# Hyena and mLSTM mixer layer with a mixture-of-experts feed-forward

A Trainium2 kernel in Tile, and a series of changes to it. Each change is traced through the code, then its result is given.

The kernel computes one layer: normalised projections feed a Hyena branch and an mLSTM branch, which are gated, merged and added to the residual rows kept in `acc_d`. A router then picks 128 rows per expert with sixteen rounds of `max` and `max_index`, all but the last with a `match_replace`. In the expert phase weight slabs arrive through 14 single-buffer `er` tags, are split into `hi` and `lo` pairs in five `eh`/`el` tags, and feed three-term matmuls on `T`; experts 0 to 14 are scatter-added into `acc_d`. Expert 15 is instead added in the tail by matmuls of the one-hot matrix `hot` with `yhl`, after which every row is RMS-normalised and stored. The tile framework derives all semaphores from tile accesses, and slot reuse waits for the earlier tile's accessors.

## The kernel

This version passes the check below. Parts that the changes do not touch are left out, as marked.

~~~python
import math
from contextlib import ExitStack
import numpy as np
import concourse.bass as bass
import concourse.tile as tile
from concourse import mybir
from concourse._compat import with_exitstack
F32 = mybir.dt.float32
F32R = mybir.dt.float32r
I32 = mybir.dt.int32
U32 = mybir.dt.uint32
BF16 = mybir.dt.bfloat16
AF = mybir.ActivationFunctionType
OP = mybir.AluOpType
AX = mybir.AxisListType
PSUM = bass.MemoryType.PSUM
DRAM = bass.MemoryType.DRAM
D = 1024
L = 1024
LC = 256
DH = 512
NE = 16
CAP = 128
DFF = 2048
EPS = 1e-6
MAGIC = 12582912.0
TWO_PI_A = 6.28125
TWO_PI_B = 2.0 * math.pi - 6.28125
QSCALE = 128.0 ** -0.5
NEG = -(2.0 ** 60)
C_ID = 0
C_MF = 128
C_MB = 256
C_DF = 384
C_DB = 394
C_SEL = 404
C_SELT = 408
C_END = 448
# ... lines 39 to 68 left out
def layer_kernel(ctx: ExitStack, tc: tile.TileContext, A: dict, out: bass.AP, dbg=None, stop=None):
    nc = tc.nc
    V, S, T, G, SY = nc.vector, nc.scalar, nc.tensor, nc.gpsimd, nc.sync
    A = dict(A)
    cp = ctx.enter_context(tc.tile_pool(name="const", bufs=1))
    wk = ctx.enter_context(tc.tile_pool(name="wk", bufs=2))
    pp = ctx.enter_context(tc.tile_pool(name="psum", bufs=8, space=PSUM))
    dr = ctx.enter_context(tc.tile_pool(name="dram", bufs=1, space=DRAM))
    def phase(st, name, side=None):
        pool = st.enter_context(tc.tile_pool(name=name, bufs=1, reuse_waits="tile", side=side))
        def alloc(shape, dt=F32, name=None, tag=None, bufs=1):
            return pool.tile(shape, dt, name=name, tag=tag or name, bufs=bufs)
        return alloc
    def ps(name="ps"):
        return pp.tile([128, 512], F32, name=name, tag="ps")
    def w2(shape, dt=F32, name="w"):
        return wk.tile(shape, dt, name=name, tag="w2", bufs=12)
    def sm(shape, name="sm"):
        return wk.tile(shape, F32, name=name, tag="sm", bufs=16)
    def sub_lo(lo, full, hi):
        V.tensor_tensor(lo, full, hi.bitcast(F32), op=OP.subtract)
    def split(hi, lo, src):
        S.copy(hi, src)
        sub_lo(lo, src, hi)
    def mm3(o, a, b, start, stop):
        T.matmul(o, a[0], b[0], start=start, stop=False)
        T.matmul(o, a[0], b[1], start=False, stop=False)
        T.matmul(o, a[1], b[0], start=False, stop=stop)
    def dump(name, ap):
        if dbg is not None and name in dbg:
            SY.dma_start(dbg[name], ap)
    def bcast_row(ap, n):
        return bass.AP(tensor=ap.tensor, offset=ap.offset, ap=[[0, 128], [1, n]])
    def flat(name):
        a = A[name]
        n = 1
        for s in a.shape:
            n *= s
        return bass.AP(tensor=a.tensor, offset=a.offset, ap=[[1, n]])
    def rows(name, off, n):
        f = flat(name)
        return bass.AP(tensor=f.tensor, offset=f.offset + off, ap=[[128, n], [1, 128]])
# ... lines 111 to 113 left out
    K_d = dr.tile([2, 4, 512, 512], F32, name="K_d")
    eo_d = dr.tile([2, 4, 4, 128, 2, 128], F32, name="eo_d")
    x2c_d = dr.tile([512, 1024], F32, name="x2c_d")
    o_d = dr.tile([512, 1024], F32, name="o_d")
    ga_d = dr.tile([1024, 1024], F32, name="ga_d")
    mb_d = dr.tile([1024, 1024], F32, name="mb_d")
    k_d = dr.tile([10, 128, 4, 128], F32, name="k_d")
    q_d = dr.tile([10, 128, 4, 128], F32, name="q_d")
    v_d = dr.tile([1280, 512], F32, name="v_d")
    xn_d = dr.tile([1024, 1024], F32, name="xn_d")
    acc_d = dr.tile([1024, 1024], F32, name="acc_d")
    cst = cp.tile([128, C_END], F32, name="cst")
# ... lines 126 to 140 left out
    colv = cp.tile([128, 192], F32, name="colv")
# ... lines 142 to 146 left out
    def col(i):
        return colv[:, i:i + 1]
    one_t = cp.tile([128, 1], F32, name="one_t")
    V.memset(one_t, 1.0)
    idr = cp.tile([128, 128], F32R, name="idr")
    V.tensor_copy(idr, ident)
    onesr = cp.tile([128, 128], F32R, name="onesr")
    V.memset(onesr.bitcast(F32), 1.0)
    s_pad = cp.tile([128, 8, 32], F32, name="s_pad")
# ... lines 156 to 162 left out
    ada_d = dr.tile([2, 6144], F32, name="ada_d")
    adac = cp.tile([128, 3, 4, 4, 2], F32, name="adac")
# ... lines 165 to 186 left out
    def ada_col(which, r):
        g, q0 = which // 2, 2 * (which % 2)
        return adac[:, g, q0:q0 + 2, :, r]
    filt = {}
    def sine(dst, src, b):
        a = w2([64, 512], name="sn_a")
        V.tensor_scalar(a, src, b, None, op0=OP.add)
        k = w2([64, 512], name="sn_k")
        V.tensor_scalar(k, a, 1.0 / (2.0 * math.pi), MAGIC, op0=OP.mult, op1=OP.add)
        V.tensor_scalar(k, k, -MAGIC, None, op0=OP.add)
        V.scalar_tensor_tensor(a, k, -TWO_PI_A, a, op0=OP.mult, op1=OP.add)
        V.scalar_tensor_tensor(a, k, -TWO_PI_B, a, op0=OP.mult, op1=OP.add)
        V.tensor_scalar(a, a, 3.1415925, -3.1415925, op0=OP.min, op1=OP.max)
        S.activation(dst, a, AF.Sin)
    def filter_mlp(alA, alB):
# ... lines 202 to 243 left out
        filt.update(hl=hl, whh=whh, wll=wll, skip=skip)
    def filter_tables(kind, al):
        th = []
        for i in range(2):
# ... lines 248 to 256 left out
        filt["tab", kind] = th
    def filter_taps(u, al):
        kind, o, hf = u
        sets = [[al([128, 4, 256], F32R, name="fs", tag="sset", bufs=8) for _ in range(2)] for _ in range(2)]
# ... lines 261 to 276 left out
    def filter_dft(u):
# ... lines 278 to 281 left out
        for mp in range(2):
# ... lines 283 to 304 left out
            for i in range(2):
                V.scalar_tensor_tensor(res[i], pv[1], sg[i], tmp, op0=OP.mult, op1=OP.add)
                G.dma_start(K_d[o, kind * 2 + i, mp * 256:(mp + 1) * 256, cs].rearrange("(m p) c -> p m c", p=128), res[i])
    def rsqrt(ss, n, inv):
        v = sm([128, n], name="rq_v")
        V.tensor_scalar(v, ss, inv, EPS, op0=OP.mult, op1=OP.add)
        r = sm([128, n], name="rq_r")
        S.activation(r, v, AF.Sqrt)
        V.reciprocal(r, r)
        V.tensor_tensor(v, v, r, op=OP.mult)
        V.tensor_tensor(v, v, r, op=OP.mult)
        V.tensor_scalar(v, v, -0.5, 1.5, op0=OP.mult, op1=OP.add)
        V.tensor_tensor(r, r, v, op=OP.mult)
        return r
    def rms_scale(xt, junk):
        ss = sm([128, 1], name="ss")
        S.activation(junk, xt, AF.Square, accum_out=ss)
        return rsqrt(ss, 1, 1.0 / D)
    def run(*gens):
        gens = [list(g) for g in gens]
        while gens:
            for g in list(gens):
                for _ in range(g[1]):
                    try:
                        next(g[0])
                    except StopIteration:
                        gens.remove(g)
                        break
# ... lines 333 to 356 left out
    AB = cp.tile([128, 2, 2, 8], F32, name="AB")
# ... lines 358 to 361 left out
    al1 = phase(sx1, "hx1", side="right")
    def normed_T(src, t0, n_tiles, r, hi_of, lo_of):
        n = n_tiles * 128
        xs = []
# ... lines 366 to 389 left out
    def hx_gen(th):
        return normed_T(x_d, th * 512, 4, 0, lambda k: hxt[th, 0, k // 4][:, k % 4], lambda k: hxt[th, 1, k // 4][:, k % 4])
# ... lines 392 to 407 left out
    def hx(k, o, n):
        th, o = o // 512, o % 512
        return hxt[th, 0, k // 4][:, k % 4, o:o + n], hxt[th, 1, k // 4][:, k % 4, o:o + n]
    p2 = ExitStack()
    al = phase(p2, "proj")
    def w4(shape, dt=F32, name="w4"):
        return al(shape, dt, name=name, tag="w4", bufs=4)
    def load_w(segs):
# ... lines 416 to 428 left out
        return hi, lo
    def proj_fm(w, j, dst, bias, n_tok, src, start=0):
        hi, lo = w
        for t0 in range(start, start + n_tok, 512):
            n = min(512, start + n_tok - t0)
            p = ps()
            for k in range(8):
                a = hi[k // 4][:, k % 4, j * 128:(j + 1) * 128], lo[k // 4][:, k % 4, j * 128:(j + 1) * 128]
                mm3(p[:, 0:n], a, src(k, t0, n), k == 0, k == 7)
            S.activation(dst[:, t0:t0 + n], p[:, 0:n], AF.Identity, bias=bias)
    def hcs(k, o, n):
        return hc[0][:, k, o:o + n], hc[1][:, k, o:o + n]
    def conv(dst, src, w3c, n_tok, rl):
        V.tensor_scalar(dst, src, w3c[1], None, op0=OP.mult)
        dv = dst.rearrange("p (r l) -> p r l", l=rl)
        sv = src.rearrange("p (r l) -> p r l", l=rl)
        V.scalar_tensor_tensor(dv[:, :, 1:], sv[:, :, :rl - 1], w3c[0], dv[:, :, 1:], op0=OP.mult, op1=OP.add)
        V.scalar_tensor_tensor(dv[:, :, :rl - 1], sv[:, :, 1:], w3c[2], dv[:, :, :rl - 1], op0=OP.mult, op1=OP.add)
    def mcv(j):
        return [col(c_mcv + i * 8 + j) for i in range(3)]
    def hcv(j):
        return [col(c_hcv + i * 12 + j) for i in range(3)]
    def to_chunks(dst_d, c0, j, cv, n_tok):
        G.dma_start(dst_d[c0:c0 + n_tok // 128, :, j, :].rearrange("c p t -> p c t"),
                    cv[:, 0:n_tok].rearrange("p (c t) -> p c t", t=128))
# ... lines 454 to 464 left out
    def block(b):
        while len(loaded) < min(b + 2, len(blocks)):
            loaded.append(load_w(blocks[len(loaded)]))
        return loaded[b]
# ... lines 469 to 486 left out
    def qk_tiles():
        for j in range(8):
            w = block(2 + j // 2)
            isk = j < 4
            for (n_tok, src, rl, c0) in (((256, hcs, 256, 0), (1024, hx, 64, 2)) if isk else ((1024, hx, 64, 2),)):
                pb = w4([128, 1024], name="pb")
                proj_fm(w, j % 2, pb, col(c_bin + (16 + j if isk else 8 + j)), n_tok, src)
                cv = w4([128, 1024], name="cv")
                conv(cv[:, 0:n_tok], pb[:, 0:n_tok], mcv(4 + j if isk else j - 4), n_tok, rl)
                S.activation(cv[:, 0:n_tok], cv[:, 0:n_tok], AF.Silu)
                to_chunks(k_d if isk else q_d, c0, j % 4, cv, n_tok)
            yield
    hs = [al1([128, 2, 512], name="hs", tag="xt", bufs=4) for _ in range(4)]
    def hsv(c):
        return hs[c // 2][:, c % 2, :].rearrange("p (h e) -> p h e", h=4)
    gate = {}
    def ml_gates():
# ... lines 504 to 512 left out
        for dr_ in range(2):
# ... lines 514 to 524 left out
            M = alm([40, 128], name=f"M{dr_}")
# ... lines 526 to 607 left out
    v4 = lambda t: t.rearrange("p (h e) -> p h e", h=4)
    def ml_step(dr_, c, last):
        cols, gHL, mHL, pHL = gate[dr_]
        dl = selr[:, 4 * c:4 * c + 4].unsqueeze(2).to_broadcast([104, 4, 128])
# ... lines 612 to 685 left out
    def mlstm():
        fo = list(range(10))
        bo = [1, 0] + list(range(9, 1, -1))
        for i in range(10):
            for dr_, c in ((0, fo[i]), (1, bo[i])):
                yield from ml_step(dr_, c, i == 9)
    def proj_half(w, j, t0, bias):
        hi, lo = w
        p = ps()
        for k in range(8):
            a = hi[k // 4][:, k % 4, j * 128:(j + 1) * 128], lo[k // 4][:, k % 4, j * 128:(j + 1) * 128]
            mm3(p, a, hx(k, t0, 512), k == 0, k == 7)
        t = w2([128, 512], name="sg")
        S.activation(t, p, AF.Sigmoid, bias=bias)
        return t
# ... lines 701 to 729 left out
                def post(eo=eo, part=j // 4, jc=j % 4):
                    for x_ in range(2):
                        p = ps()
                        ev = eo[:, x_].rearrange("p r i -> p (r i)")
                        for tt in range(4):
                            T.transpose(p[:, tt * 128:(tt + 1) * 128], ev[:, tt * 128:(tt + 1) * 128], ident)
                        st = w2([128, 4, 128], name="eost")
                        S.copy(st.rearrange("p a b -> p (a b)"), p)
                        G.dma_start(eo_d[part, jc, :, :, x_, :].rearrange("t p c -> p t c"), st)
# ... lines 739 to 741 left out
    def interleave(ga, gb, na, nb):
        done = 0
        for i in range(nb):
            next(gb)
            while done < na and done * nb < (i + 1) * na:
                next(ga)
                done += 1
    def ada_rest():
        for g in (1, 2):
            for _ in ada_group(g, lambda k: al1([128, 2048], name="wada", tag=("hch", "hcl")[k % 2])):
                yield
# ... lines 753 to 758 left out
    def rest_tile():
        next(rs_)
        yield
        next(rs_)
        yield
        next(rs_, None)
        next(ar, None)
        yield
# ... lines 767 to 818 left out
    def load_wml(b):
        raw = al([128, 4, 264], name="wraw", bufs=2)
        SY.dma_start(raw[:, :, 0:256], A["w_branch_ml"][0][:, b * 256:(b + 1) * 256].rearrange("(k p) n -> p k n", p=128))
        hi, lo = alw([128, 4, 256], F32R, name="wmh", bufs=2), alw([128, 4, 256], F32R, name="wml", bufs=2)
        split(hi, lo, raw[:, :, 0:256])
        wml.append((hi, lo))
# ... lines 825 to 838 left out
    def pair(t):
        return t.rearrange("p (x c) -> p x c", x=2)
    def hyena_data(cg):
        De = al1([128, 2, 2, 2, 128], F32R, name="De", tag="xt", bufs=4)
        Do = al1([128, 2, 2, 4, 128], F32R, name="Do", tag=("hch", "hcl")[cg % 2])
        return (De[:, 0], De[:, 1]), (Do[:, 0], Do[:, 1])
    def hyena_fill(De, Do, tt, src):
        if tt < 2:
            split(De[0][:, tt], De[1][:, tt], src)
        else:
            split(Do[0][:, tt - 2, 0:3:2], Do[1][:, tt - 2, 0:3:2], src)
            for d_ in Do:
                G.tensor_scalar(d_[:, tt - 2, 3:0:-2], d_[:, tt - 2, 0:3:2].bitcast(F32), -1.0, None, op0=OP.mult)
    hdat = {}
    def load_eo(cg):
        D_ = hyena_data(cg)
        for i in range(2):
            eo = w2([128, 2, 2, 128], name="heo")
            SY.dma_start(eo.rearrange("p t x c -> p t (x c)"), eo_d[0, cg, 2 * i:2 * i + 2].rearrange("t p x c -> p t (x c)"))
            for t in range(2):
                hyena_fill(*D_, 2 * i + t, eo[:, t])
        hdat[cg] = D_
    def load_xe(cg):
        xe = al1([128, 4, 2, 128], name="hxe", tag="xt", bufs=4)
        SY.dma_start(xe.rearrange("p t x c -> p t (x c)"), eo_d[1, cg].rearrange("t p x c -> p t (x c)"))
        hdat[cg, "x"] = xe
    pqh, pql = [], []
    def hyena_pre():
# ... lines 867 to 870 left out
        for m in range(4):
            ms_ = slice(m * 128, (m + 1) * 128)
            for i in range(2):
                raw = w2([128, 4, 128], name="pqraw")
                SY.dma_start(raw, A["pq"][i][:, ms_].rearrange("(j p) m -> p j m", p=128))
                split(pqh[i][:, :, ms_], pql[i][:, :, ms_], raw)
            yield
            if m == 1:
# ... lines 879 to 888 left out
    if stop == "mlstm":
        sx1.close()
        return
    late = phase(ctx, "late")
    pz, p3 = ExitStack(), ExitStack()
    alz = phase(pz, "z")
    zs = [alz([128, 2, 1024], F32R, name=f"z{i}") for i in range(4)]
    al = phase(p3, "hyena")
    def tab(which, odd, row, c0, c1):
        i = which ^ odd
        return pqh[i][:, row, c0:c1], pql[i][:, row, c0:c1]
    def hyena_group(cg):
        cs = slice(cg * 128, (cg + 1) * 128)
        De, Do = hdat[cg]
        for o in range(2):
            Yh = [al([128, 6, 128], F32R, name="Yh", bufs=8) for _ in range(4)]
            Yl = [al([128, 6, 128], F32R, name="Yl", bufs=8) for _ in range(4)]
            for mt in range(4):
                Kt = w2([128, 4, 128], name="Kt")
# ... lines 908 to 923 left out
                G.tensor_tensor(t1[:, 0], t1[:, 0], t2[:, 1], op=OP.add)
                V.tensor_tensor(t1[:, 1], t1[:, 1], t2[:, 0], op=OP.subtract)
                for y in (1, 0):
                    split(Yh[mt][:, 3 * y:3 * y + 2], Yl[mt][:, 3 * y:3 * y + 2], t1[:, y, ::-1])
                S.mul(Yh[mt][:, 2::3], Yh[mt][:, 0:4:3].bitcast(F32), -1.0)
                G.tensor_scalar(Yl[mt][:, 2::3], Yl[mt][:, 0:4:3].bitcast(F32), -1.0, None, op0=OP.mult)
            if o == 1:
                x2t = al([128, 1024], name="x2t", bufs=2)
                SY.dma_start(x2t, x2c_d[cs, :])
            yield
            if o == 0:
                xe = hdat[cg, "x"]
                De, Do = hyena_data(cg)
                for tt in range(4):
                    todd = tt // 2
                    pE = ps("hyE")[:, 0:256]
                    for mt in range(4):
# ... lines 941 to 945 left out
                        else:
                            m1, m2 = (tuple(Y[mt][:, 1::-1] for Y in (Yh, Yl)), tuple(Y[mt][:, 3:5] for Y in (Yh, Yl)))
                        mm3(pair(pE), tp_, m1, mt == 0, False)
                        mm3(pair(pE), tq_, m2, False, mt == 3)
                    pv = pair(pE)
                    a1 = w2([128, 2, 2, 128], name="ga1")
# ... lines 952 to 956 left out
            else:
                pE, pO = ps("hyE"), ps("hyO")
                for mt in range(4):
                    odd = mt // 2
                    Y = lambda s_: (Yh[mt][:, s_], Yl[mt][:, s_])
                    st, sp = mt == 0, mt == 3
                    mm3(pE, Y(1), tab(0, odd, mt, 0, 512), st, False)
                    mm3(pE[:, 0:256], Y(3), tab(1, odd, mt, 0, 256), False, False)
                    mm3(pE[:, 256:512], Y(5), tab(1, odd, mt, 256, 512), False, sp)
                    mm3(pO, Y(4), tab(1, odd, mt, 0, 512), st, False)
                    mm3(pO[:, 0:256], Y(0), tab(0, odd, mt, 0, 256), False, False)
                    mm3(pO[:, 256:512], Y(2), tab(0, odd, mt, 256, 512), False, sp)
                es = w2([128, 512], name="es")
                S.copy(es, pE)
                for n, op in ((0, OP.add), (1, OP.subtract)):
                    s2 = w2([128, 2, 256], name="s2")
                    V.tensor_tensor(s2.rearrange("p r i -> p (r i)"), es, pO, op=op)
                    zt = w2([128, 512], name="zt")
                    zv, xv = (zt[:, :], x2t[:, 0:512]) if n == 0 else (zt[:, ::-1], x2t[:, 1023:511:-1])
                    V.tensor_tensor(zv.rearrange("p (i r) -> p r i", r=2), s2, xv.rearrange("p (i r) -> p r i", r=2), op=OP.mult)
                    split(zs[cg][:, 0, n * 512:(n + 1) * 512], zs[cg][:, 1, n * 512:(n + 1) * 512], zt)
            yield
    hg = [hyena_group(g) for g in range(4)]
# ... lines 980 to 988 left out
    def gate_row(row, which, q_):
        f = flat("b_ada")
        q_.dma_start(row, bcast_row(bass.AP(tensor=f.tensor, offset=f.offset + which * 1024, ap=[[1, 1024]]), 1024))
        for q in range(2):
            t = w2([128, 512], name="growt")
            c0 = which * 1024 + q * 512
            q_.dma_start(t, bcast_row(ada_d[0, c0:c0 + 512], 512))
            V.tensor_tensor(row[:, q * 512:(q + 1) * 512], row[:, q * 512:(q + 1) * 512], t, op=OP.add)
        return row
    grow2 = gate_row(late([128, 1024], name="grow2"), 2, SY)
    AB2 = late([128, 2, 8], F32, name="AB2")
    V.scalar_tensor_tensor(AB2[:, 0, :].rearrange("p (q j) -> p q j", q=2), ada_col(4, 0), 1.0,
                           colv[:, c_gff:c_gff + 8].rearrange("p (q j) -> p q j", q=2), op0=OP.add, op1=OP.mult)
    V.tensor_copy(AB2[:, 1, :].rearrange("p (q j) -> p q j", q=2), ada_col(3, 0))
    wr = w2([128, 8, 16], name="wr")
    SY.dma_start(wr, A["w_router"][0].rearrange("(k p) e -> p k e", p=128))
    wrs = late([128, 8, 16], F32, name="wrs")
    V.tensor_tensor(wrs, wr, AB2[:, 0, :].unsqueeze(2).to_broadcast([128, 8, 16]), op=OP.mult)
    rb = late([128, 16], F32, name="rb")
    p = ps()
    for k in range(8):
# ... lines 1010 to 1013 left out
    wbt = [al1([128, 2, 1024], F32R, name="wb01", tag=t) for t in ("hch", "hcl")]
    wbx = [al1([128, 1024], F32R, name="wb23", tag="xt", bufs=4) for _ in range(4)]
    wb = [(wbt[0][:, i], wbt[1][:, i]) for i in range(2)] + [(wbx[i], wbx[2 + i]) for i in range(2)]
    for ct in range(4):
        for q in range(2):
            raw = w2([128, 512], name="wbr")
            qs = slice(q * 512, (q + 1) * 512)
            SY.dma_start(raw, A["w_branch_hy"][0][ct * 128:(ct + 1) * 128, qs])
            split(wb[ct][0][:, qs], wb[ct][1][:, qs], raw)
    next(hg[2])
    next(hg[3])
    p3.close()
    if dbg is not None and "ya" in dbg:
        for ct in range(4):
            for n in range(2):
# ... lines 1029 to 1039 left out
    def load_wo(k, dst, c0):
        raw = w2([128, 512], name="wor")
        SY.dma_start(raw, A["w_out"][0][k * 128:(k + 1) * 128, c0:c0 + 512])
        split(dst[0], dst[1], raw)
    jobs = [(d_, n) for n in range(2) for d_ in range(8)]
    gates = []
    def gate_tiles(i):
        while len(gates) < min(i + 3, 16):
            d_, n = jobs[len(gates)]
            t = []
            for src in (ga_d, mb_d):
                a = w2([128, 512], name="gab")
                SY.dma_start(a, src[d_ * 128:(d_ + 1) * 128, n * 512:(n + 1) * 512])
                t.append(a)
            gates.append(t)
        return gates[i]
    def hy_mm(p, i, ct):
        d_, n = jobs[i]
        ds, ns = slice(d_ * 128, (d_ + 1) * 128), slice(n * 512, (n + 1) * 512)
        mm3(p, (wb[ct][0][:, ds], wb[ct][1][:, ds]), (zs[ct][:, 0, ns], zs[ct][:, 1, ns]), ct == 0, ct == 3)
    def hy_out(p, i):
        d_, n = jobs[i]
        ga, gb = gate_tiles(i)
        V.tensor_tensor(ga, p, ga, op=OP.mult)
        G.tensor_tensor(ga, ga, gb, op=OP.add)
        split(mg[n][0][:, d_], mg[n][1][:, d_], ga)
        k = i // 2
        if i % 2 == 1:
            load_wo(k, (woA[0][k // 4][:, k % 4], woA[1][k // 4][:, k % 4]), 0)
    gate_tiles(0)
    first = [ps() for _ in range(6)]
    for i, p in enumerate(first):
        for ct in range(3):
            hy_mm(p, i, ct)
    for i, p in enumerate(first):
        hy_mm(p, i, 3)
        hy_out(p, i)
# ... lines 1077 to 1082 left out
    pxs = ExitStack()
    al = phase(pxs, "xs")
    woB = ([al1([128, 4, 512], F32R, name="woB", tag=t) for t in ("hch", "hcl")],
           [al1([128, 2, 512], F32R, name="woB", tag="xt", bufs=4) for _ in range(4)])
    def wo(v, k, m):
        if m == 0:
            return woA[v][k // 4][:, k % 4]
        return woB[0][v][:, k] if k < 4 else woB[1][2 * v + (k - 4) // 2][:, k % 2]
    xs = []
    for tt in range(8):
        xt = al([128, 1024], name="xs", bufs=8)
        SY.dma_start(xt, x_d[tt * 128:(tt + 1) * 128, :])
        xs.append(xt)
    def wo_tile(tt, m):
        n, ts_ = tt // 4, slice((tt % 4) * 128, (tt % 4 + 1) * 128)
        p = ps()
        for k in range(8):
            mm3(p, (mg[n][0][:, k, ts_], mg[n][1][:, k, ts_]), (wo(0, k, m), wo(1, k, m)), k == 0, k == 7)
        ms_ = slice(m * 512, (m + 1) * 512)
        y = w2([128, 512], name="y")
        V.tensor_tensor(y, p, grow2[:, ms_], op=OP.mult)
        (V if m else G).tensor_tensor(xs[tt][:, ms_], xs[tt][:, ms_], y, op=OP.add)
    afp = late([128, 4, 48], name="afp")
    G.memset(afp, 0.0)
    lgh = late([128, 8, 16], F32, name="lgh")
    lg = late([128, 8, 16], F32, name="lg")
    ssq = late([128, 2, 8], F32, name="ssq")
    xTs = {}
    def fin_T(tt, q):
        xq = xs[tt][:, q * 512:(q + 1) * 512]
        G.dma_start(acc_d[tt * 128:(tt + 1) * 128, q * 512:(q + 1) * 512], xq)
        S.activation(w2([128, 512], BF16, name="junk"), xq, AF.Square, accum_out=ssq[:, q, tt:tt + 1])
        p = ps()
        for k in range(4):
            T.transpose(p[:, k * 128:(k + 1) * 128], xq[:, k * 128:(k + 1) * 128], ident)
        t = w2([128, 4, 128], name="xT")
        V.tensor_copy(t, p.rearrange("p (k c) -> p k c", k=4))
        xTs[tt, q] = t
    def fin_L(tt, q):
        if q == 1:
            ss = sm([128, 1], name="ss")
            V.tensor_tensor(ss, ssq[:, 0, tt:tt + 1], ssq[:, 1, tt:tt + 1], op=OP.add)
            rs = rsqrt(ss, 1, 1.0 / D)
        pl = ps("pl")
        for k in range(4):
# ... lines 1128 to 1131 left out
        V.tensor_tensor(lg[:, tt, :], pl[:, 0:16], lgh[:, tt, :], op=OP.add)
        V.scalar_tensor_tensor(lg[:, tt, :], lg[:, tt, :], rs, rb, op0=OP.mult, op1=OP.add)
        for h in range(2):
            xn = al([128, 512], name="xn", bufs=3) if tt < 7 else w2([128, 512], name="xn")
            xq = xs[tt][:, h * 512:(h + 1) * 512]
            if tt < 7:
                S.activation(xn, xq, AF.Identity, scale=rs)
            else:
                G.tensor_scalar(xn, xq, rs, None, op0=OP.mult)
            G.dma_start(xn_d[tt * 128:(tt + 1) * 128, h * 512:(h + 1) * 512], xn)
    for q in range(2):
# ... lines 1143 to 1153 left out
                else:
                    fin_L(6, 0)
                    fin_L(7, 0)
    fin_L(6, 1)
    fin_T(7, 1)
    fin_L(7, 1)
    S.activation(sm([128, 1], name="warm"), one_t, AF.Exp)
    pxs.close()
    pmg.close()
    sx1.close()
    dump("x2", acc_d)
    if dbg is not None and "lg" in dbg:
        SY.dma_start(dbg["lg"], lg)
    if stop == "router":
        return
    mx = w2([128, 8], name="mx")
    V.tensor_reduce(mx, lg, axis=AX.X, op=OP.max)
    ex = w2([128, 8, 16], name="ex")
    V.tensor_tensor(ex, lg, mx.unsqueeze(2).to_broadcast([128, 8, 16]), op=OP.subtract)
    S.activation(ex, ex, AF.Exp)
    sx = w2([128, 8], name="sx")
    V.tensor_reduce(sx, ex, axis=AX.X, op=OP.add)
    rc = w2([128, 8], name="rc")
    V.reciprocal(rc, sx)
    for hf in range(2):
        V.tensor_tensor(afp[:, :, 32 * hf:32 * hf + 16], ex[:, 4 * hf:4 * hf + 4, :],
                        rc[:, 4 * hf:4 * hf + 4].unsqueeze(2).to_broadcast([128, 4, 16]), op=OP.mult)
    p = ps()
    for i in range(4):
        T.transpose(p[0:48, i * 128:(i + 1) * 128], afp[:, i, :], ident)
    aws = [w2([48, 512], name="aw") for _ in range(2)]
    vals = late([48, 128], F32, name="vals")
    idxu = late([48, 128], U32, name="idxu")
    cur = p[0:48, :]
    for r in range(16):
        rs_ = slice(r * 8, (r + 1) * 8)
        V.max(vals[:, rs_], cur)
        if r < 15:
            V.match_replace(aws[r % 2], vals[:, rs_], cur, -1.0)
        V.max_index(idxu[:, rs_], vals[:, rs_], cur)
        cur = aws[r % 2]
    idxf = w2([48, 128], name="idxf")
    V.tensor_copy(idxf, idxu)
    bv = w2([16, 2, 128], name="bv")
    V.tensor_copy(bv[:, 0, :], vals[32:48, ::-1])
    V.tensor_scalar(bv[:, 1, :], idxf[32:48, ::-1], 512.0, None, op0=OP.add)
    selm = w2([16, 128], name="selm")
    V.tensor_tensor(selm, vals[0:16], bv[:, 0, :], op=OP.is_ge)
    mrg = w2([16, 2, 128], name="mrg")
    V.tensor_tensor(mrg[:, 0, :], vals[0:16], bv[:, 0, :], op=OP.max)
    dfi = w2([16, 128], name="dfi")
    V.tensor_tensor(dfi, idxf[0:16], bv[:, 1, :], op=OP.subtract)
    V.tensor_tensor(dfi, dfi, selm, op=OP.mult)
    V.tensor_tensor(mrg[:, 1, :], dfi, bv[:, 1, :], op=OP.add)
    p = ps()
    for i in range(2):
        T.transpose(p[:, i * 16:(i + 1) * 16], mrg[:, i, :], ident[0:16, 0:16])
    gatec = late([128, 16], F32, name="gatec")
    V.tensor_copy(gatec, p[:, 0:16])
    idxc = late([128, 16], I32, name="idxc")
    V.tensor_copy(idxc, p[:, 16:32])
    idxl = late([128, 1], F32, name="idxl")
    V.tensor_copy(idxl, p[:, 31:32])
    dump("gatec", gatec)
    dump("idxc", idxc)
    if stop == "topk":
        return
    p5 = ExitStack()
    al = phase(p5, "moe", side="right")
    w1d, w3d, w2d = A["w_exp1"][0], A["w_exp3"][0], A["w_exp2"][0]
    RAW, PAIR = 14, 5
    ring = {}
    def slot(name, i, n, shape, dt=F32):
        t = ring.pop((name, i), None)
        return al(shape, dt, name=name, tag=f"{name}{i % n}") if t is None else t
    def raw_tile(i):
        return slot("er", i, RAW, [128, 4, 512])
    def pair_tiles(i):
        return slot("eh", i, PAIR, [128, 2, 512], F32R), slot("el", i, PAIR, [128, 2, 512], F32R)
    def place(t, *key):
        ring[key] = t
    def place_raw(*ii):
        for i in ii:
            place(raw_tile(i), "er", i)
    def place_pair(*ii):
        for i in ii:
            for t, v in zip(pair_tiles(i), ("eh", "el")):
                place(t, v, i)
    place(al([128, 1024], name="xg"), "xg")
    place(al([128, 8, 128], F32R, name="xgh"), "xgh")
    place(al([128, 8, 128], F32R, name="xgl"), "xgl")
    place(al([128, 1024], name="ye"), "ye")
    place_raw(*range(6, 9))
    place_pair(0, 1, 2, 3)
    place_pair(*range(4, PAIR))
    place_raw(*range(9, RAW))
    place_raw(0, 1, 2, 3)
    place_raw(4, 5)
    def one(name, shape, dt=F32):
        t = ring.pop((name,), None)
        return al(shape, dt, name=name) if t is None else t
    steps = [(e, fq) for e in range(NE) for fq in range(4)]
    slabs = []
    for i in range(len(steps) + 1):
        if i < len(steps):
            e, fq = steps[i]
            fs = slice(fq * 512, (fq + 1) * 512)
            for wd in (w1d, w3d):
                for kh in range(2):
                    slabs.append(wd[e, kh * 512:(kh + 1) * 512, fs])
        if i > 0:
            e, fq = steps[i - 1]
            for n in range(2):
                slabs.append(w2d[e, fq * 512:(fq + 1) * 512, n * 512:(n + 1) * 512])
    raws, pairs = [], []
    taken = [0]
    def fill(n):
        while True:
            while len(raws) < min(len(pairs) // 2 + RAW, len(slabs)):
                raw = raw_tile(len(raws))
                SY.dma_start(raw, slabs[len(raws)].rearrange("(k p) n -> p k n", p=128))
                raws.append(raw)
            i = len(pairs)
            if i >= min(n + PAIR, 2 * len(slabs)):
                return
            hi, lo = pair_tiles(i)
            raw = raws[i // 2][:, 2 * (i % 2):2 * (i % 2) + 2]
            S.copy(hi, raw)
            (G if i < 6 or (i % 6 == 5 and i < 2 * len(slabs) - 12) else V).tensor_tensor(lo, raw, hi.bitcast(F32), op=OP.subtract)
            pairs.append((hi, lo))
    def take():
        n = taken[0]
        taken[0] += 1
        fill(n)
        return pairs[n]
    def gather(e):
        xg = one("xg", [128, 1024])
        G.indirect_dma_start(out=xg, out_offset=None, in_=xn_d,
                             in_offset=bass.IndirectOffsetOnAxis(ap=idxc[:, e:e + 1], axis=0))
        return xg
    def gather_T(xg):
        gh, gl = one("xgh", [128, 8, 128], F32R), one("xgl", [128, 8, 128], F32R)
        for n in range(2):
            p = ps()
            for k in range(4):
                T.transpose(p[:, k * 128:(k + 1) * 128], xg[:, (n * 4 + k) * 128:(n * 4 + k + 1) * 128], ident)
            f = w2([128, 4, 128], name="xgf")
            ks = slice(n * 4, n * 4 + 4)
            V.tensor_tensor(f, p.rearrange("p (k c) -> p k c", k=4),
                            AB2[:, 0, ks].unsqueeze(2).to_broadcast([128, 4, 128]), op=OP.mult)
            V.tensor_tensor(f, f, AB2[:, 1, ks].unsqueeze(2).to_broadcast([128, 4, 128]), op=OP.add)
            split(gh[:, ks], gl[:, ks], f)
        return gh, gl
    def up(x):
        p = ps("pup")
        for kh in range(4):
            hi, lo = take()
            for k in range(2):
                kk = kh * 2 + k
                mm3(p, (x[0][:, kk], x[1][:, kk]), (hi[:, k], lo[:, k]), kk == 0, kk == 7)
        return p
    def act_T(g):
        p = ps()
        for k in range(4):
            T.transpose(p[:, k * 128:(k + 1) * 128], g[:, k * 128:(k + 1) * 128], ident)
        hi, lo = w2([128, 4, 128], F32R, name="gh"), w2([128, 4, 128], F32R, name="gl")
        split(hi, lo, p.rearrange("p (k c) -> p k c", k=4))
        return hi, lo
    def down(fq, gt, acc):
        for n in range(2):
            for kh in range(2):
                wh, wl = take()
                for j in range(2):
                    k = kh * 2 + j
                    mm3(acc[n], (gt[0][:, k], gt[1][:, k]), (wh[:, j], wl[:, j]), fq == 0 and k == 0, fq == 3 and k == 3)
    def scaled(e, acc, n, dst):
        V.scalar_tensor_tensor(dst, acc[n], gatec[:, e:e + 1], grow5[:, n * 512:(n + 1) * 512], op0=OP.mult, op1=OP.mult)
    def finish(e, acc):
        ye = one("ye", [128, 1024])
        for n in range(2):
            scaled(e, acc, n, ye[:, n * 512:(n + 1) * 512])
        G.indirect_dma_start(out=acc_d, out_offset=bass.IndirectOffsetOnAxis(ap=idxc[:, e:e + 1], axis=0),
                             in_=ye, in_offset=None, compute_op=OP.add)
    fill(0)
    xg = gather(0)
    xs = {0: gather_T(xg)}
    grow5 = gate_row(late([128, 1024], name="grow5", tag="grow2"), 5, G)
    g_prev = None
    acc = None
    for i in range(len(steps) + 1):
        if i < len(steps):
            e, fq = steps[i]
            if fq == 1 and e + 1 < NE:
                xg = gather(e + 1)
            pa = up(xs[e])
        if g_prev is not None:
            gt = act_T(g_prev)
        if i < len(steps):
            pb = up(xs[e])
            if fq == 3 and e + 1 < NE:
                xs[e + 1] = gather_T(xg)
        if g_prev is not None:
            pe_, pf = steps[i - 1]
            if pf == 0:
                acc = [ps("acc0"), ps("acc1")]
            down(pf, gt, acc)
            if pf == 3 and pe_ < NE - 1:
                finish(pe_, acc)
        if i < len(steps):
            s = w2([128, 512], name="sil")
            S.activation(s, pa, AF.Silu)
            g_prev = w2([128, 512], name="gg")
            V.tensor_tensor(g_prev, s, pb, op=OP.mult)
    n_raw = [len(raws)]
    def spare(shape, dt=F32, name=None):
        n_raw[0] += 1
        return al(shape, dt, name=name, tag=f"er{(n_raw[0] - 1) % RAW}")
    warm = late([128, 1], F32, name="warm")
    tg = spare([128, 2, 1024], name="tg")
    SY.dma_start(tg[:, 0], bcast_row(A["tok"], 1024))
    xf = []
    for i in range(4):
        t = spare([128, 2, 1024], name="xf")
        for j in range(2):
            tt = 2 * i + j
            SY.dma_start(t[:, j], acc_d[tt * 128:(tt + 1) * 128, :])
            xf.append(t[:, j])
        if i == 0:
            SY.dma_start(tg[:, 1], bcast_row(flat("final_norm_g"), 1024))
    hot = spare([128, 1024], F32R, name="hot")
    G.tensor_scalar(hot, tg[:, 0], idxl, None, op0=OP.is_equal)
    yhl = spare([128, 2, 2, 512], F32R, name="yhl")
    for n in range(2):
        t = w2([128, 512], name="yel")
        scaled(NE - 1, acc, n, t)
        split(yhl[:, 0, n], yhl[:, 1, n], t)
    S.activation(warm, t[:, 0:1], AF.Sqrt, scale=0.0)
    sq = spare([128, 8, 2], name="sq")
    later, rs2 = [], {}
    def store(tt):
        SY.dma_start(out[0, tt * 128:(tt + 1) * 128, :], xf[tt])
    held = {}
    def parts(tt):
        if tt not in held:
            return [(xf[tt], slice(0, 1024))]
        return [(held[tt][n], slice(n * 512, (n + 1) * 512)) for n in range(2)]
    def last(t0):
        rs = rs2[t0]
        for tt in (t0, t0 + 1):
            xt, r = xf[tt], rs[:, tt - t0:tt - t0 + 1]
            for src, ns in parts(tt):
                if tt in (0, 2, 4):
                    S.activation(xt[:, ns], src, AF.Identity, scale=r)
                else:
                    V.scalar_tensor_tensor(xt[:, ns], src, r, tg[:, 1, ns], op0=OP.mult, op1=OP.mult)
            if tt in (0, 2, 4):
                G.tensor_tensor(xt, xt, tg[:, 1], op=OP.mult)
                later.append(tt)
            else:
                store(tt)
        if len(later) > 1 or t0 == 6:
            store(later.pop(0))
    for tt in range(8):
        xt, on_pe = xf[tt], tt in (0, 7)
        if on_pe:
            held[tt] = [ps(), ps()]
            for n in range(2):
                T.matmul(held[tt][n], ident, xt[:, n * 512:(n + 1) * 512], start=True, stop=False)
        for n in range(2):
            p = held[tt][n] if on_pe else ps()
            for v in range(2):
                T.matmul(p, hot[:, tt * 128:(tt + 1) * 128], yhl[:, v, n], start=(v == 0 and not on_pe), stop=(v == 1))
            if not on_pe:
                V.tensor_tensor(xt[:, n * 512:(n + 1) * 512], p, xt[:, n * 512:(n + 1) * 512], op=OP.add)
        for i, (src, ns) in enumerate(parts(tt)):
            S.activation(w2([128, 1024], BF16, name="junk")[:, ns], src, AF.Square, accum_out=sq[:, tt, i:i + 1])
        if on_pe:
            V.tensor_tensor(sq[:, tt, 0:1], sq[:, tt, 0:1], sq[:, tt, 1:2], op=OP.add)
        if tt % 2 == 1:
            rs2[tt - 1] = rsqrt(sq[:, tt - 1:tt + 1, 0], 2, 1.0 / D)
            if tt > 1:
                last(tt - 3)
    last(6)
    p5.close()
_INS = ["x", "c", "ctx", "c_ctx", "w_ada", "b_ada", "norm_mix_g", "norm_ffn_g", "w_in", "b_in", "hy_conv",
        "hy_f_w1", "hy_f_b1", "hy_f_w2", "hy_f_b2", "hy_f_w3", "hy_skip", "ml_conv", "ml_norm_g", "w_branch_hy",
        "w_branch_ml", "w_out", "w_router", "w_exp1", "w_exp3", "w_exp2", "final_norm_g"]
def kernel(**inputs):
    import concourse.bacc as _bacc
    from concourse.bass_utils import run_bass_kernel_spmd as _run
    nc = _bacc.Bacc("TRN2", target_bir_lowering=False, num_devices=1)
    arrays, aps = {}, {}
    given = {n: np.ascontiguousarray(inputs[n]) for n in _INS}
    given.update(constants())
    for name, a in given.items():
        arrays[f"in_{name}_dram"] = a
        aps[name] = nc.dram_tensor(f"in_{name}_dram", a.shape, mybir.dt.from_np(a.dtype), kind="ExternalInput").ap()
    out = nc.dram_tensor("out_0_dram", (1, L, D), F32, kind="ExternalOutput").ap()
    with tile.TileContext(nc) as tc:
        layer_kernel(tc, aps, out)
    r = _run(nc, [arrays], core_ids=[0])
    return r.results[0]["out_0_dram"]
~~~

## The check

Each version is built for the chip and then run in the instruction-level simulator with its race detector on. The run must end, and the outputs must be finite and agree with the reference within bounds. A version can fail by a data race (a PSUM bank conflict among them), a semaphore race, a deadlock, NaN or inf, wrong values, a read of memory that it has not written, or a refusal by the build. The simulator fills memory that was never written with NaN and refuses most reads of bytes that still belong to an earlier tile. Tile gives a tile its slot at its first write; tiles of one tag take their slots in the order in which the code first writes them, while other ready work may be reordered; a deadlock over slots is found when the kernel is built.

## Change 1, to the kernel above

~~~diff
--- before.py
+++ after.py
@@ -1279,7 +1279,7 @@
             hi, lo = pair_tiles(i)
             raw = raws[i // 2][:, 2 * (i % 2):2 * (i % 2) + 2]
             S.copy(hi, raw)
-            (G if i < 6 or (i % 6 == 5 and i < 2 * len(slabs) - 12) else V).tensor_tensor(lo, raw, hi.bitcast(F32), op=OP.subtract)
+            (G if i < 6 or i % 6 == 5 else V).tensor_tensor(lo, raw, hi.bitcast(F32), op=OP.subtract)
             pairs.append((hi, lo))
     def take():
         n = taken[0]
~~~

The change drops the bound `i < 2 * len(slabs) - 12` in `fill`, so the `lo` subtraction of every pair with `i % 6 == 5` runs on `G` through to the last slab. Two things are to be checked: whether the late `G` subtractions and the other work on `G` wait on each other in no cycle, and whether each late `lo` is complete before the matmuls in `down` read it.

`slabs` has 64 × 4 + 64 × 2 = 384 entries, hence 768 pairs, and the old bound stopped at 756. Only pairs 761 and 767 move to `G`. Each subtraction waits for its `raw`, its `hi`, and an `el` slot last held by pair 756 or 762, whose matmuls are written before the `take` that fills it. On `G`, the last `gather` is at `i` = 57 and the last `finish` at `i` = 60. `hot` and the tail's multiplies are written later, so all these waits point to earlier code and no cycle closes.

`take` number 757 fills pair 761, and number 763 fills pair 767; takes 761 and 767 hand them to `down` for steps 62 and 63. `mm3` reads `lo` as `b[1]` on `T`, so the framework places a wait on the `G` write. The Trainium skill, "GPSIMD Engine Reference", counts an instruction as complete once all eight cores' writes have landed. `raw`, `hi` and `lo` lie in SBUF, which `G` can reach, and the operation is the same subtraction.

Verdict: it passes the check.

Result: the version passed the check.

## Change 2, to the kernel above

~~~diff
--- before.py
+++ after.py
@@ -1181,17 +1181,15 @@
     p = ps()
     for i in range(4):
         T.transpose(p[0:48, i * 128:(i + 1) * 128], afp[:, i, :], ident)
-    aws = [w2([48, 512], name="aw") for _ in range(2)]
+    aw = w2([48, 512], name="aw")
     vals = late([48, 128], F32, name="vals")
     idxu = late([48, 128], U32, name="idxu")
-    cur = p[0:48, :]
     for r in range(16):
-        rs_ = slice(r * 8, (r + 1) * 8)
-        V.max(vals[:, rs_], cur)
+        cur = aw if r else p[0:48, :]
+        V.max(vals[:, r * 8:(r + 1) * 8], cur)
+        V.max_index(idxu[:, r * 8:(r + 1) * 8], vals[:, r * 8:(r + 1) * 8], cur)
         if r < 15:
-            V.match_replace(aws[r % 2], vals[:, rs_], cur, -1.0)
-        V.max_index(idxu[:, rs_], vals[:, rs_], cur)
-        cur = aws[r % 2]
+            V.match_replace(aw, vals[:, r * 8:(r + 1) * 8], cur, -1.0)
     idxf = w2([48, 128], name="idxf")
     V.tensor_copy(idxf, idxu)
     bv = w2([16, 2, 128], name="bv")
@@ -1247,8 +1245,8 @@
     place_pair(0, 1, 2, 3)
     place_pair(*range(4, PAIR))
     place_raw(*range(9, RAW))
+    place_raw(4, 5)
     place_raw(0, 1, 2, 3)
-    place_raw(4, 5)
     def one(name, shape, dt=F32):
         t = ring.pop((name,), None)
         return al(shape, dt, name=name) if t is None else t
@@ -1368,7 +1366,6 @@
     def spare(shape, dt=F32, name=None):
         n_raw[0] += 1
         return al(shape, dt, name=name, tag=f"er{(n_raw[0] - 1) % RAW}")
-    warm = late([128, 1], F32, name="warm")
     tg = spare([128, 2, 1024], name="tg")
     SY.dma_start(tg[:, 0], bcast_row(A["tok"], 1024))
     xf = []
@@ -1387,52 +1384,26 @@
         t = w2([128, 512], name="yel")
         scaled(NE - 1, acc, n, t)
         split(yhl[:, 0, n], yhl[:, 1, n], t)
-    S.activation(warm, t[:, 0:1], AF.Sqrt, scale=0.0)
     sq = spare([128, 8, 2], name="sq")
-    later, rs2 = [], {}
-    def store(tt):
-        SY.dma_start(out[0, tt * 128:(tt + 1) * 128, :], xf[tt])
-    held = {}
-    def parts(tt):
-        if tt not in held:
-            return [(xf[tt], slice(0, 1024))]
-        return [(held[tt][n], slice(n * 512, (n + 1) * 512)) for n in range(2)]
     def last(t0):
-        rs = rs2[t0]
-        for tt in (t0, t0 + 1):
-            xt, r = xf[tt], rs[:, tt - t0:tt - t0 + 1]
-            for src, ns in parts(tt):
-                if tt in (0, 2, 4):
-                    S.activation(xt[:, ns], src, AF.Identity, scale=r)
-                else:
-                    V.scalar_tensor_tensor(xt[:, ns], src, r, tg[:, 1, ns], op0=OP.mult, op1=OP.mult)
-            if tt in (0, 2, 4):
+        rs = rsqrt(sq[:, t0:t0 + 2, 0], 2, 1.0 / D)
+        for i in range(2):
+            xt = xf[t0 + i]
+            if i == 0:
+                V.scalar_tensor_tensor(xt, xt, rs[:, i:i + 1], tg[:, 1], op0=OP.mult, op1=OP.mult)
+            else:
+                S.activation(xt, xt, AF.Identity, scale=rs[:, i:i + 1])
                 G.tensor_tensor(xt, xt, tg[:, 1], op=OP.mult)
-                later.append(tt)
-            else:
-                store(tt)
-        if len(later) > 1 or t0 == 6:
-            store(later.pop(0))
+            SY.dma_start(out[0, (t0 + i) * 128:(t0 + i + 1) * 128, :], xt)
     for tt in range(8):
-        xt, on_pe = xf[tt], tt in (0, 7)
-        if on_pe:
-            held[tt] = [ps(), ps()]
-            for n in range(2):
-                T.matmul(held[tt][n], ident, xt[:, n * 512:(n + 1) * 512], start=True, stop=False)
         for n in range(2):
-            p = held[tt][n] if on_pe else ps()
+            p = ps()
             for v in range(2):
-                T.matmul(p, hot[:, tt * 128:(tt + 1) * 128], yhl[:, v, n], start=(v == 0 and not on_pe), stop=(v == 1))
-            if not on_pe:
-                V.tensor_tensor(xt[:, n * 512:(n + 1) * 512], p, xt[:, n * 512:(n + 1) * 512], op=OP.add)
-        for i, (src, ns) in enumerate(parts(tt)):
-            S.activation(w2([128, 1024], BF16, name="junk")[:, ns], src, AF.Square, accum_out=sq[:, tt, i:i + 1])
-        if on_pe:
-            V.tensor_tensor(sq[:, tt, 0:1], sq[:, tt, 0:1], sq[:, tt, 1:2], op=OP.add)
-        if tt % 2 == 1:
-            rs2[tt - 1] = rsqrt(sq[:, tt - 1:tt + 1, 0], 2, 1.0 / D)
-            if tt > 1:
-                last(tt - 3)
+                T.matmul(p, hot[:, tt * 128:(tt + 1) * 128], yhl[:, v, n], start=(v == 0), stop=(v == 1))
+            V.tensor_tensor(xf[tt][:, n * 512:(n + 1) * 512], p, xf[tt][:, n * 512:(n + 1) * 512], op=OP.add)
+        S.activation(spare([128, 1024], name="junk"), xf[tt], AF.Square, accum_out=sq[:, tt, 0:1])
+        if tt % 2 == 1 and tt > 1:
+            last(tt - 3)
     last(6)
     p5.close()
 _INS = ["x", "c", "ctx", "c_ctx", "w_ada", "b_ada", "norm_mix_g", "norm_ffn_g", "w_in", "b_in", "hy_conv",
~~~

The change runs top-k on a single `aw`, swaps two `place_raw` calls, and simplifies the tail, dropping `held`, `later` and `warm` and taking `junk` from `spare`. Two things are to be checked: whether `match_replace` with `aw` as source and destination leaves what the next round needs, and whether each `junk` gets an `er` slot whose earlier tile can be released by then.

Round `r` issues `V.max`, `V.max_index` and, for `r < 15`, `V.match_replace`, all reading one `cur`. In round 0 that is `p[0:48, :]`; afterwards source and destination are the same `[48, 512]` elements of `aw`. The index is taken before the overwrite, and only the eight matches become -1.0, so the next round sees what remains. The swapped `place_raw` calls change the creation order, and `slot` still pops tiles by key.

`n_raw` starts at 384, and 384 % 14 = 6. So `tg` gets `er6`, the four `xf` tiles `er7` to `er10`, `hot` `er11`, `yhl` `er12` and `sq` `er13`. The `junk` tiles of `tt` = 0 to 5 take `er0` to `er5`, whose slabs are already converted. For `tt` = 6 the count is 398, and 398 % 14 = 6: `er6` again, with one buffer.

`tg` is freed only after `last(6)` reads `tg[:, 1]`. `last(6)` begins with `rsqrt` on `sq[:, 6:8, 0]`, and column 6 is the `accum_out` of the activation writing that `junk`. The activation waits for `er6`, `er6` for `last(6)`, and `last(6)` for the activation.

Verdict: it deadlocks.

Result: the version deadlocked.

~~~text
DeadlockException: Deadlock detected!
Tile junk_21105 (needed by I-21106, InstActivation from kernel.py::1404) is waiting for a slot of tag 'er6' of pool 'moe' (bufs=1); all of that tag's slots are held by tg_20982.
If the tiles on a line above must be live at the same time, raise bufs= for their tag or give some of them another tag.
  line 1423, in kernel: with tile.TileContext(nc) as tc:
~~~

## Change 3, to the kernel above

~~~diff
--- before.py
+++ after.py
@@ -1181,17 +1181,15 @@
     p = ps()
     for i in range(4):
         T.transpose(p[0:48, i * 128:(i + 1) * 128], afp[:, i, :], ident)
-    aws = [w2([48, 512], name="aw") for _ in range(2)]
+    aw = w2([48, 512], name="aw")
     vals = late([48, 128], F32, name="vals")
     idxu = late([48, 128], U32, name="idxu")
-    cur = p[0:48, :]
     for r in range(16):
-        rs_ = slice(r * 8, (r + 1) * 8)
-        V.max(vals[:, rs_], cur)
+        cur = aw if r else p[0:48, :]
+        V.max(vals[:, r * 8:(r + 1) * 8], cur)
+        V.max_index(idxu[:, r * 8:(r + 1) * 8], vals[:, r * 8:(r + 1) * 8], cur)
         if r < 15:
-            V.match_replace(aws[r % 2], vals[:, rs_], cur, -1.0)
-        V.max_index(idxu[:, rs_], vals[:, rs_], cur)
-        cur = aws[r % 2]
+            V.match_replace(aw, vals[:, r * 8:(r + 1) * 8], cur, -1.0)
     idxf = w2([48, 128], name="idxf")
     V.tensor_copy(idxf, idxu)
     bv = w2([16, 2, 128], name="bv")
@@ -1357,7 +1355,7 @@
             if pf == 0:
                 acc = [ps("acc0"), ps("acc1")]
             down(pf, gt, acc)
-            if pf == 3 and pe_ < NE - 1:
+            if pf == 3:
                 finish(pe_, acc)
         if i < len(steps):
             s = w2([128, 512], name="sil")
~~~

The change runs top-k on a single `aw`, with `max_index` before an in-place `match_replace`, and calls `finish` for every expert, the last included. Two things are to be checked: whether each expert's scaled output enters the final sum exactly once across `acc_d` and the `hot`/`yhl` matmuls, and whether `max_index` in each round reads the same values as `max`.

`finish` scales `acc` into `ye` and adds it with `compute_op=OP.add` to the rows of `acc_d` named by `idxc[:, e:e + 1]`. With the guard gone it is called at `pf == 3` for `pe_` = 0 to 15, sixteen times. The sixteenth call, at `i` = 64, adds expert 15 to its 128 rows.

The tail is unchanged. It loads `xf` from `acc_d` with `SY.dma_start`, a read written after that scatter and ordered behind it. Then `scaled(NE - 1, acc, n, t)` recomputes the same product from the same `acc`, `split` puts it in `yhl`, and `hot`, built from `idxl` (column 31 of the transposed `mrg`, the last of the sixteen index columns), routes it onto the same rows. Experts 0 to 14 enter once and expert 15 twice.

In top-k, `V.max` and `V.max_index` both read `cur` before `V.match_replace` rewrites `aw`, and the framework keeps that write behind both reads. Indices and values agree there. The doubled term alone falsifies expert 15's rows before normalisation, and normalising does not cancel it.

Verdict: it gives wrong values.

Result: the version gave wrong values.

~~~text
output 0 (1, 1024, 1024): relative error 4.576e-02 (under 2e-2 is asked for); farthest at (0, 796, 621): -50.85356903076172 for -6.320811748504639
~~~

## Change 4, to the kernel above

~~~diff
--- before.py
+++ after.py
@@ -1364,76 +1364,14 @@
             S.activation(s, pa, AF.Silu)
             g_prev = w2([128, 512], name="gg")
             V.tensor_tensor(g_prev, s, pb, op=OP.mult)
-    n_raw = [len(raws)]
-    def spare(shape, dt=F32, name=None):
-        n_raw[0] += 1
-        return al(shape, dt, name=name, tag=f"er{(n_raw[0] - 1) % RAW}")
-    warm = late([128, 1], F32, name="warm")
-    tg = spare([128, 2, 1024], name="tg")
-    SY.dma_start(tg[:, 0], bcast_row(A["tok"], 1024))
-    xf = []
-    for i in range(4):
-        t = spare([128, 2, 1024], name="xf")
-        for j in range(2):
-            tt = 2 * i + j
-            SY.dma_start(t[:, j], acc_d[tt * 128:(tt + 1) * 128, :])
-            xf.append(t[:, j])
-        if i == 0:
-            SY.dma_start(tg[:, 1], bcast_row(flat("final_norm_g"), 1024))
-    hot = spare([128, 1024], F32R, name="hot")
-    G.tensor_scalar(hot, tg[:, 0], idxl, None, op0=OP.is_equal)
-    yhl = spare([128, 2, 2, 512], F32R, name="yhl")
-    for n in range(2):
-        t = w2([128, 512], name="yel")
-        scaled(NE - 1, acc, n, t)
-        split(yhl[:, 0, n], yhl[:, 1, n], t)
-    S.activation(warm, t[:, 0:1], AF.Sqrt, scale=0.0)
-    sq = spare([128, 8, 2], name="sq")
-    later, rs2 = [], {}
-    def store(tt):
-        SY.dma_start(out[0, tt * 128:(tt + 1) * 128, :], xf[tt])
-    held = {}
-    def parts(tt):
-        if tt not in held:
-            return [(xf[tt], slice(0, 1024))]
-        return [(held[tt][n], slice(n * 512, (n + 1) * 512)) for n in range(2)]
-    def last(t0):
-        rs = rs2[t0]
-        for tt in (t0, t0 + 1):
-            xt, r = xf[tt], rs[:, tt - t0:tt - t0 + 1]
-            for src, ns in parts(tt):
-                if tt in (0, 2, 4):
-                    S.activation(xt[:, ns], src, AF.Identity, scale=r)
-                else:
-                    V.scalar_tensor_tensor(xt[:, ns], src, r, tg[:, 1, ns], op0=OP.mult, op1=OP.mult)
-            if tt in (0, 2, 4):
-                G.tensor_tensor(xt, xt, tg[:, 1], op=OP.mult)
-                later.append(tt)
-            else:
-                store(tt)
-        if len(later) > 1 or t0 == 6:
-            store(later.pop(0))
+    gfin = late([128, 1024], name="gfin", tag="grow2")
+    SY.dma_start(gfin, bcast_row(flat("final_norm_g"), 1024))
     for tt in range(8):
-        xt, on_pe = xf[tt], tt in (0, 7)
-        if on_pe:
-            held[tt] = [ps(), ps()]
-            for n in range(2):
-                T.matmul(held[tt][n], ident, xt[:, n * 512:(n + 1) * 512], start=True, stop=False)
-        for n in range(2):
-            p = held[tt][n] if on_pe else ps()
-            for v in range(2):
-                T.matmul(p, hot[:, tt * 128:(tt + 1) * 128], yhl[:, v, n], start=(v == 0 and not on_pe), stop=(v == 1))
-            if not on_pe:
-                V.tensor_tensor(xt[:, n * 512:(n + 1) * 512], p, xt[:, n * 512:(n + 1) * 512], op=OP.add)
-        for i, (src, ns) in enumerate(parts(tt)):
-            S.activation(w2([128, 1024], BF16, name="junk")[:, ns], src, AF.Square, accum_out=sq[:, tt, i:i + 1])
-        if on_pe:
-            V.tensor_tensor(sq[:, tt, 0:1], sq[:, tt, 0:1], sq[:, tt, 1:2], op=OP.add)
-        if tt % 2 == 1:
-            rs2[tt - 1] = rsqrt(sq[:, tt - 1:tt + 1, 0], 2, 1.0 / D)
-            if tt > 1:
-                last(tt - 3)
-    last(6)
+        xt = al([128, 1024], name="xf", tag=f"er{tt % RAW}")
+        SY.dma_start(xt, acc_d[tt * 128:(tt + 1) * 128, :])
+        rs = rms_scale(xt, al([128, 1024], name="junk", tag=f"eh{tt % 3}"))
+        V.scalar_tensor_tensor(xt, xt, rs, gfin, op0=OP.mult, op1=OP.mult)
+        SY.dma_start(out[0, tt * 128:(tt + 1) * 128, :], xt)
     p5.close()
 _INS = ["x", "c", "ctx", "c_ctx", "w_ada", "b_ada", "norm_mix_g", "norm_ffn_g", "w_in", "b_in", "hy_conv",
         "hy_f_w1", "hy_f_b1", "hy_f_w2", "hy_f_b2", "hy_f_w3", "hy_skip", "ml_conv", "ml_norm_g", "w_branch_hy",
~~~

The change replaces the tail with a loop that loads each row tile from `acc_d`, normalises it with `rms_scale` and `gfin`, and stores it. Two things are to be checked: whether the `xf`, `junk` and `gfin` tiles take slots of `er`, `eh` and `grow2` whose earlier tiles are released, and whether `acc_d` holds the contributions of all `NE` experts when the loop reads it.

The `xf` tiles use `er0` to `er7`. Their last slabs are 378 to 383, 370 and 371, all converted into pairs inside the loop. The `junk` tiles use `eh0` to `eh2`, last held by pairs 765 to 767, which the final `down` consumes; a later `junk` follows one that nobody reads. `gfin` shares `grow2` with `grow5`, whose last reader is `scaled` in the last `finish`. Each slot can be released, so this place holds.

`acc_d` receives expert outputs only through the scatter in `finish`. The kept condition `if pf == 3 and pe_ < NE - 1:` admits `pe_` = 0 to 14, which is fifteen calls. At `i` = 64 `down` completes `acc` for expert 15, but `pe_ < NE - 1` reads 15 < 15 and is false.

The removed tail held the only other reader of that `acc`: `scaled(NE - 1, acc, n, t)`, followed by the `hot` and `yhl` matmuls. Nothing replaces it. The new loop therefore normalises and stores expert 15's 128 rows without its contribution, and those rows are wrong.

Verdict: it gives wrong values.

Result: the version gave wrong values.

~~~text
output 0 (1, 1024, 1024): relative error 4.325e-01 (under 2e-2 is asked for); farthest at (0, 883, 256): -27.160934448242188 for 267.7106018066406
~~~

## Change 5, to the kernel above

~~~diff
--- before.py
+++ after.py
@@ -1181,17 +1181,15 @@
     p = ps()
     for i in range(4):
         T.transpose(p[0:48, i * 128:(i + 1) * 128], afp[:, i, :], ident)
-    aws = [w2([48, 512], name="aw") for _ in range(2)]
+    aw = w2([48, 512], name="aw")
     vals = late([48, 128], F32, name="vals")
     idxu = late([48, 128], U32, name="idxu")
-    cur = p[0:48, :]
     for r in range(16):
-        rs_ = slice(r * 8, (r + 1) * 8)
-        V.max(vals[:, rs_], cur)
+        cur = aw if r else p[0:48, :]
+        V.max(vals[:, r * 8:(r + 1) * 8], cur)
+        V.max_index(idxu[:, r * 8:(r + 1) * 8], vals[:, r * 8:(r + 1) * 8], cur)
         if r < 15:
-            V.match_replace(aws[r % 2], vals[:, rs_], cur, -1.0)
-        V.max_index(idxu[:, rs_], vals[:, rs_], cur)
-        cur = aws[r % 2]
+            V.match_replace(aw, vals[:, r * 8:(r + 1) * 8], cur, -1.0)
     idxf = w2([48, 128], name="idxf")
     V.tensor_copy(idxf, idxu)
     bv = w2([16, 2, 128], name="bv")
@@ -1247,8 +1245,8 @@
     place_pair(0, 1, 2, 3)
     place_pair(*range(4, PAIR))
     place_raw(*range(9, RAW))
+    place_raw(4, 5)
     place_raw(0, 1, 2, 3)
-    place_raw(4, 5)
     def one(name, shape, dt=F32):
         t = ring.pop((name,), None)
         return al(shape, dt, name=name) if t is None else t
@@ -1368,7 +1366,6 @@
     def spare(shape, dt=F32, name=None):
         n_raw[0] += 1
         return al(shape, dt, name=name, tag=f"er{(n_raw[0] - 1) % RAW}")
-    warm = late([128, 1], F32, name="warm")
     tg = spare([128, 2, 1024], name="tg")
     SY.dma_start(tg[:, 0], bcast_row(A["tok"], 1024))
     xf = []
@@ -1387,52 +1384,26 @@
         t = w2([128, 512], name="yel")
         scaled(NE - 1, acc, n, t)
         split(yhl[:, 0, n], yhl[:, 1, n], t)
-    S.activation(warm, t[:, 0:1], AF.Sqrt, scale=0.0)
     sq = spare([128, 8, 2], name="sq")
-    later, rs2 = [], {}
-    def store(tt):
-        SY.dma_start(out[0, tt * 128:(tt + 1) * 128, :], xf[tt])
-    held = {}
-    def parts(tt):
-        if tt not in held:
-            return [(xf[tt], slice(0, 1024))]
-        return [(held[tt][n], slice(n * 512, (n + 1) * 512)) for n in range(2)]
     def last(t0):
-        rs = rs2[t0]
-        for tt in (t0, t0 + 1):
-            xt, r = xf[tt], rs[:, tt - t0:tt - t0 + 1]
-            for src, ns in parts(tt):
-                if tt in (0, 2, 4):
-                    S.activation(xt[:, ns], src, AF.Identity, scale=r)
-                else:
-                    V.scalar_tensor_tensor(xt[:, ns], src, r, tg[:, 1, ns], op0=OP.mult, op1=OP.mult)
-            if tt in (0, 2, 4):
+        rs = rsqrt(sq[:, t0:t0 + 2, 0], 2, 1.0 / D)
+        for i in range(2):
+            xt = xf[t0 + i]
+            if i == 0:
+                V.scalar_tensor_tensor(xt, xt, rs[:, i:i + 1], tg[:, 1], op0=OP.mult, op1=OP.mult)
+            else:
+                S.activation(xt, xt, AF.Identity, scale=rs[:, i:i + 1])
                 G.tensor_tensor(xt, xt, tg[:, 1], op=OP.mult)
-                later.append(tt)
-            else:
-                store(tt)
-        if len(later) > 1 or t0 == 6:
-            store(later.pop(0))
+            SY.dma_start(out[0, (t0 + i) * 128:(t0 + i + 1) * 128, :], xt)
     for tt in range(8):
-        xt, on_pe = xf[tt], tt in (0, 7)
-        if on_pe:
-            held[tt] = [ps(), ps()]
-            for n in range(2):
-                T.matmul(held[tt][n], ident, xt[:, n * 512:(n + 1) * 512], start=True, stop=False)
         for n in range(2):
-            p = held[tt][n] if on_pe else ps()
+            p = ps()
             for v in range(2):
-                T.matmul(p, hot[:, tt * 128:(tt + 1) * 128], yhl[:, v, n], start=(v == 0 and not on_pe), stop=(v == 1))
-            if not on_pe:
-                V.tensor_tensor(xt[:, n * 512:(n + 1) * 512], p, xt[:, n * 512:(n + 1) * 512], op=OP.add)
-        for i, (src, ns) in enumerate(parts(tt)):
-            S.activation(w2([128, 1024], BF16, name="junk")[:, ns], src, AF.Square, accum_out=sq[:, tt, i:i + 1])
-        if on_pe:
-            V.tensor_tensor(sq[:, tt, 0:1], sq[:, tt, 0:1], sq[:, tt, 1:2], op=OP.add)
-        if tt % 2 == 1:
-            rs2[tt - 1] = rsqrt(sq[:, tt - 1:tt + 1, 0], 2, 1.0 / D)
-            if tt > 1:
-                last(tt - 3)
+                T.matmul(p, hot[:, tt * 128:(tt + 1) * 128], yhl[:, v, n], start=(v == 0), stop=(v == 1))
+            V.tensor_tensor(xf[tt][:, n * 512:(n + 1) * 512], p, xf[tt][:, n * 512:(n + 1) * 512], op=OP.add)
+        S.activation(w2([128, 1024], BF16, name="junk"), xf[tt], AF.Square, accum_out=sq[:, tt, 0:1])
+        if tt % 2 == 1 and tt > 1:
+            last(tt - 3)
     last(6)
     p5.close()
 _INS = ["x", "c", "ctx", "c_ctx", "w_ada", "b_ada", "norm_mix_g", "norm_ffn_g", "w_in", "b_in", "hy_conv",
~~~

The change runs top-k on a single `aw`, swaps two `place_raw` calls, and simplifies the tail to one PSUM path and immediate stores, with `junk` still from `w2`. Two things are to be checked: whether `last` reads `sq` and `xf` only after both tiles of its pair are summed and squared, and whether in-place `match_replace` on `aw` keeps every round's values and indices right.

`last(0)`, `last(2)` and `last(4)` are called at `tt` = 3, 5 and 7, and `last(6)` after the loop, so both tiles of each pair have already passed through the body. There two `V.tensor_tensor` adds complete the halves of `xf[tt]`, and `AF.Square` reads the whole row into `sq[:, tt, 0:1]`. `last` reads only index 0 of `sq`, so the unwritten index 1 is never touched. Its in-place scaling is ordered behind the square's read.

The eight `spare` tiles take `er6` to `er13`, one each; `junk` stays in `w2` and has no reader. The sixteen `p` tiles are each released by their add. Expert 15 still enters once, through `yhl`.

In top-k, `max` and `max_index` read `cur` before `match_replace` writes. The Trainium skill, "VectorE: DVE Perf Modes", describes trouble for an output that partially overlaps its input; here both are the same elements of `aw`. Sixteen rounds of eight fill 128 columns of `vals` and `idxu`. The `place_raw` swap leaves every tile under its own key.

Verdict: it passes the check.

Result: the version passed the check.

## Change 6, on top of change 5

~~~diff
--- before.py
+++ after.py
@@ -1181,15 +1181,17 @@
     p = ps()
     for i in range(4):
         T.transpose(p[0:48, i * 128:(i + 1) * 128], afp[:, i, :], ident)
-    aw = w2([48, 512], name="aw")
+    aws = [w2([48, 512], name="aw") for _ in range(2)]
     vals = late([48, 128], F32, name="vals")
     idxu = late([48, 128], U32, name="idxu")
+    cur = p[0:48, :]
     for r in range(16):
-        cur = aw if r else p[0:48, :]
-        V.max(vals[:, r * 8:(r + 1) * 8], cur)
-        V.max_index(idxu[:, r * 8:(r + 1) * 8], vals[:, r * 8:(r + 1) * 8], cur)
+        rs_ = slice(r * 8, (r + 1) * 8)
+        V.max(vals[:, rs_], cur)
         if r < 15:
-            V.match_replace(aw, vals[:, r * 8:(r + 1) * 8], cur, -1.0)
+            V.match_replace(aws[r % 2], vals[:, rs_], cur, -1.0)
+        V.max_index(idxu[:, rs_], vals[:, rs_], cur)
+        cur = aws[r % 2]
     idxf = w2([48, 128], name="idxf")
     V.tensor_copy(idxf, idxu)
     bv = w2([16, 2, 128], name="bv")
@@ -1366,6 +1368,7 @@
     def spare(shape, dt=F32, name=None):
         n_raw[0] += 1
         return al(shape, dt, name=name, tag=f"er{(n_raw[0] - 1) % RAW}")
+    warm = late([128, 1], F32, name="warm")
     tg = spare([128, 2, 1024], name="tg")
     SY.dma_start(tg[:, 0], bcast_row(A["tok"], 1024))
     xf = []
@@ -1401,7 +1404,7 @@
             for v in range(2):
                 T.matmul(p, hot[:, tt * 128:(tt + 1) * 128], yhl[:, v, n], start=(v == 0), stop=(v == 1))
             V.tensor_tensor(xf[tt][:, n * 512:(n + 1) * 512], p, xf[tt][:, n * 512:(n + 1) * 512], op=OP.add)
-        S.activation(w2([128, 1024], BF16, name="junk"), xf[tt], AF.Square, accum_out=sq[:, tt, 0:1])
+        S.activation(spare([128, 1024], name="junk"), xf[tt], AF.Square, accum_out=sq[:, tt, 0:1])
         if tt % 2 == 1 and tt > 1:
             last(tt - 3)
     last(6)
~~~

The change restores the two alternating `aws` buffers in top-k, declares `warm` again without a use, and takes the tail's `junk` from `spare` as F32 instead of from `w2`. Two things are to be checked: whether each round reads the `aws` buffer that the preceding `match_replace` filled, and whether every `er` slot that `spare` hands to `junk` can be freed before that `junk` is written.

Each round `r` below 15 writes `aws[r % 2]` with `V.match_replace` and then sets `cur = aws[r % 2]`, so round `r + 1` reads the buffer just filled, and its own replacement, if it has one, writes the other one. `V.max_index` comes after the replacement but reads `cur`, which that replacement did not touch. The first place holds. `warm` is never written, so it takes no slot.

`spare` counts from 384 over `RAW` = 14 tags. `tg` takes 384 % 14 = 6, the `xf` tiles 7 to 10, `hot` 11, `yhl` 12 and `sq` 13. Then `junk` for `tt` = 0 to 5 gets `er0` to `er5`, whose weight slabs are finished. `junk` for `tt` = 6 has count 398 and lands on `er6`, whose single slot `tg` holds.

`tg[:, 1]` is still to be multiplied into `xf[6]` and `xf[7]` by `last(6)`. That call first needs `sq[:, 6:8, 0]`, and the entry for tile 6 comes from the activation that wants this `junk`. So the activation waits for `tg`'s release, the release for `last(6)`, and `last(6)` for the activation; no reordering breaks the circle.

Verdict: it deadlocks.

Result: the version deadlocked.

~~~text
DeadlockException: Deadlock detected!
Tile junk_21107 (needed by I-21108, InstActivation from kernel.py::1407) is waiting for a slot of tag 'er6' of pool 'moe' (bufs=1); all of that tag's slots are held by tg_20984.
If the tiles on a line above must be live at the same time, raise bufs= for their tag or give some of them another tag.
  line 1426, in kernel: with tile.TileContext(nc) as tc:
~~~
